# A change to a kernel

A Trainium2 kernel in Tile. Each change is traced through the code before it is run; then its result is given, and at the end why.

## The inputs

From the reference program:

~~~python
D_MODEL = 1024
BATCH = 1
SEQ = 256
DEPTH = 2
CHUNK = 64
Q_BLOCK = 128
ROPE_THETA = 10000.0
RMS_EPS = 1e-6
D_FF = 2816
DA_HEADS = 4
DA_HEAD_DIM = 64
DA_V_DIM = 2 * DA_HEAD_DIM
DA_WIDTH = DA_HEADS * DA_V_DIM
ML_HEADS = 4
ML_QK_DIM = 64
ML_V_DIM = 128
ML_WIDTH = ML_HEADS * ML_V_DIM
ML_CONV = 4
ML_QK_COLS = 2 * ML_HEADS * ML_QK_DIM
MIX_WIDTH = DA_WIDTH + ML_WIDTH
COLS = (DA_HEADS * 2 * DA_HEAD_DIM, DA_HEADS * 2 * DA_HEAD_DIM, DA_WIDTH,
        ML_QK_COLS, ML_WIDTH, ML_WIDTH, 2 * ML_HEADS)
SPLIT_IDX = tuple(int(s) for s in np.cumsum(COLS)[:-1])
IN_COLS = int(sum(COLS))
kernel_name = 'hybrid_diffattn_mlstm_macaron'
_drawn_inputs = setup_inputs
def setup_inputs(seed: int = 0) -> dict:
    key = jax.random.key(seed)
    ks = jax.random.split(key, 13)
    f32 = jnp.float32
    x = jax.random.normal(ks[0], (BATCH, SEQ, D_MODEL), f32)
    ffn_w_in = jax.random.normal(ks[1], (DEPTH, 2, D_MODEL, 2 * D_FF), f32) * D_MODEL ** -0.5
    ffn_w_out = jax.random.normal(ks[2], (DEPTH, 2, D_FF, D_MODEL), f32) * D_FF ** -0.5
    norm_gains = 1.0 + 0.05 * jax.random.normal(ks[3], (DEPTH, 6, D_MODEL), f32)
    mix_w_in = jax.random.normal(ks[4], (DEPTH, D_MODEL, IN_COLS), f32) * D_MODEL ** -0.5
    mix_w_out = jax.random.normal(ks[5], (DEPTH, MIX_WIDTH, D_MODEL), f32) * MIX_WIDTH ** -0.5
    da_lambda = 0.1 * jax.random.normal(ks[6], (DEPTH, 4, DA_HEAD_DIM), f32)
    da_subln_g = 1.0 + 0.05 * jax.random.normal(ks[7], (DEPTH, DA_V_DIM), f32)
    ml_conv_w = jax.random.normal(ks[8], (DEPTH, ML_CONV, ML_QK_COLS), f32) * ML_CONV ** -0.5
    ml_conv_b = 0.01 * jax.random.normal(ks[9], (DEPTH, ML_QK_COLS), f32)
    ml_gate_b = jnp.concatenate([
        0.1 * jax.random.normal(ks[10], (DEPTH, ML_HEADS), f32),
        jax.random.uniform(ks[11], (DEPTH, ML_HEADS), f32, minval=3.0, maxval=6.0)], axis=-1)
    ml_norm_g = 1.0 + 0.05 * jax.random.normal(ks[12], (DEPTH, ML_V_DIM), f32)
    return {'x': x, 'ffn_w_in': ffn_w_in, 'ffn_w_out': ffn_w_out, 'norm_gains': norm_gains,
            'mix_w_in': mix_w_in, 'mix_w_out': mix_w_out, 'da_lambda': da_lambda,
            'da_subln_g': da_subln_g, 'ml_conv_w': ml_conv_w, 'ml_conv_b': ml_conv_b,
            'ml_gate_b': ml_gate_b, 'ml_norm_g': ml_norm_g}
def setup_inputs(seed=0):
    import zlib
    import numpy as np
    out = dict(_drawn_inputs(seed))
    spreads = {}
    factors = {'ml_conv_b': 7.249}
    for name, (base, spread) in spreads.items():
        noise = np.random.default_rng([zlib.crc32(name.encode()), seed]).standard_normal(out[name].shape)
        drawn = base * np.exp(spread * noise) if base else spread * noise
        out[name] = __import__('jax').numpy.asarray(drawn.astype(out[name].dtype))
    for name, factor in factors.items():
        out[name] = (out[name] * factor).astype(out[name].dtype)
    return out
~~~

## The kernel

This version passes the check below. Parts that the changes do not touch are left out, as marked.

~~~python
import math
import numpy as np
import concourse.bass as bass
from concourse import mybir
F32 = mybir.dt.float32
F32R = mybir.dt.float32r
AF = mybir.ActivationFunctionType
ALU = mybir.AluOpType
AX = mybir.AxisListType
PSUM = bass.MemoryType.PSUM
P = 128
D = 1024
S = 256
NT = S // P
L = 2
DFF = 2816
NC_FF = DFF // 256
KT = D // P
CH = 64
EPS = 1e-6
BIG = -1.0e30
PIECES_FFN = 3 * NC_FF
MIX_GROUPS = (1536, 0, 512, 1024, 2048, 2560)
PIECES_MIX = 2 * len(MIX_GROUPS) + 4
PIECES_LAYER = 2 * PIECES_FFN + PIECES_MIX
def _lam_init(l):
    return 0.8 - 0.6 * math.exp(-0.3 * l)
def _pack(inp):
    f32 = np.float32
# ... lines 30 to 33 left out
    w = np.empty((L * PIECES_LAYER, P, 2048), f32)
    def ffn(at, l, f):
        a = w_in[l, f].reshape(2, 4, P, 2, NC_FF, 256)
        a = a.transpose(4, 0, 2, 1, 3, 5).reshape(NC_FF, 2, P, 2048)
        b = w_out[l, f].reshape(NC_FF, 2, P, D).transpose(0, 2, 1, 3).reshape(NC_FF, P, 2048)
        order = [a[0, 0], a[0, 1]]
        for c in range(1, NC_FF):
            order += [a[c, 0], a[c, 1], b[c - 1]]
        for piece in order + [b[NC_FF - 1]]:
            w[at] = piece
            at += 1
    for l in range(L):
        at = l * PIECES_LAYER
        ffn(at, l, 0)
        at += PIECES_FFN
        for n, lo in enumerate(MIX_GROUPS):
# ... lines 50 to 71 left out
    rope = np.stack([np.concatenate([cos, cos], 1), np.concatenate([-sin, sin], 1)])
# ... lines 73 to 75 left out
    first = (np.arange(S) % CH == 0)
    scan = np.stack([np.where(first, 0.0, 1.0), np.where(first, BIG, 0.0)]).astype(f32)
    arrays["ident"] = np.eye(P, dtype=f32)
    arrays["rope"] = np.ascontiguousarray(rope.reshape(2, NT, P, 64).transpose(2, 0, 1, 3).reshape(P, 256))
    arrays["mask"] = mask
    arrays["scan"] = np.ascontiguousarray(np.broadcast_to(scan.reshape(1, 512), (4, 512)))
    return arrays
class _Trunk:
    def __init__(self, tc, a, out, pools):
        self.tc, self.nc, self.a, self.out = tc, tc.nc, a, out
        self.const, self.wr, self.wl, self.wh, self.tr, self.k2, self.k4, self.ded, self.hp, self.sm, self.ps = pools
        self.piece_at = 0
        self.loaded = []
        self.n = 0
        self.turns = []
    def name(self, s):
        self.n += 1
        return f"{s}_{self.n}"
    TAGS = {"kT": ("kT", 1), "kwn": ("kwn", 2), "aT0": ("aT0", 1), "aT1": ("aT1", 1)}
    for _n in ("nat", "ra", "rb", "tmp", "y", "so", "xg"):
        TAGS[_n] = ("ev", 4)
    def t2(self, nm, shape=(P, 512), dt=F32):
        tag, bufs = self.TAGS.get(nm, ("k2", 4))
        return self.k2.tile(list(shape), dt, tag=tag, bufs=bufs, name=self.name(nm))
    def t4(self, nm, shape):
        return self.k4.tile(list(shape), F32, tag="k4", name=self.name(nm))
    def small(self, nm, shape, bufs=None):
        return self.sm.tile(list(shape), F32, tag=nm, name=self.name(nm))
    def bank(self, tag, shape=(P, 512)):
        return self.ps.tile(list(shape), F32, tag=tag, name=self.name(tag))
    def bank_pin(self):
        return self.ps.tile([P, 512], F32, tag="pin", bufs=2, name=self.name("pin"))
    def bank_tr(self, shape=(P, 512)):
        return self.ps.tile(list(shape), F32, tag="ptr", bufs=2, name=self.name("ptr"))
    def bank_bk(self, shape=(P, 512)):
        return self.ps.tile(list(shape), F32, tag="bk", bufs=4, name=self.name("bk"))
    def constants(self):
        nc, a = self.nc, self.a
        def ld(name, shape, src=None, eng=None):
            t = self.const.tile(shape, F32, name="c_" + name)
            (eng or nc.scalar).dma_start(t, a[name] if src is None else src)
            return t
        self.ident = ld("ident", [P, P])
        self.gpre = ld("gpre", [P, L * 3 * KT])
    def constants_mix(self):
        nc, a = self.nc, self.a
        def ld(name, shape, src=None):
            t = self.const.tile(shape, F32, name="c_" + name)
            nc.gpsimd.dma_start(t, a[name] if src is None else src)
            return t
        self.wg = ld("wg", [P, L, KT, 8])
        self.rope = ld("rope", [P, 2, NT, 64])
        self.convw = ld("convw", [P, L, 4, 4])
        self.convb = ld("convb", [P, L, 4])
        self.scan = ld("scan", [4, 2, S])
        self.gda = ld("gda", [P, L, P], a["gda"].partition_broadcast(P))
        self.gml = ld("gml", [P, L, P], a["gml"].partition_broadcast(P))
        self.gateb = ld("gateb", [P, L, 8], a["gateb"].partition_broadcast(P))
        for l in range(L):
            nc.gpsimd.tensor_scalar(self.gda[:, l, :], self.gda[:, l, :], 1.0 - _lam_init(l), None, op0=ALU.mult)
        nc.gpsimd.tensor_scalar(self.gml, self.gml, 0.5, None, op0=ALU.mult)
        self.wgh = self.const.tile([P, L, KT, 8], F32R, name="c_wgh")
        self.wgl = self.const.tile([P, L, KT, 8], F32R, name="c_wgl")
        nc.scalar.activation(self.wgh, self.wg, AF.Copy)
        nc.vector.tensor_tensor(self.wgl, self.wg, self.wgh.bitcast(F32), op=ALU.subtract)
        mraw = self.t2("mraw", (P, P))
        nc.gpsimd.dma_start(mraw, a["mask"])
        self.mask = self.const.tile([P, P], F32R, name="c_mask")
        self.identr = self.const.tile([P, P], F32R, name="c_identr")
        nc.scalar.activation(self.mask, mraw, AF.Copy)
        nc.scalar.activation(self.identr, self.ident, AF.Copy)
        lamv = self.t2("lamv", (P, L, 4, 64))
        nc.gpsimd.dma_start(lamv.rearrange("p l a b -> p l (a b)"), a["lam"].partition_broadcast(P))
        prod = self.t2("lamp", (P, L, 2, 64))
        nc.vector.tensor_tensor(prod, lamv[:, :, 0::2, :], lamv[:, :, 1::2, :], op=ALU.mult)
        sums = self.const.tile([P, L, 2], F32, name="c_lams")
        nc.vector.tensor_reduce(sums, prod, axis=AX.X, op=ALU.add)
        self.lamsum = sums
        self.neglam = self.const.tile([P, L], F32, name="c_neglam")
        self.ones4 = self.const.tile([4, P], F32, name="c_ones4")
        nc.gpsimd.memset(self.ones4, 1.0)
        self.hotp = self.const.tile([4, 2, P], F32, name="c_hotp")
        nc.vector.tensor_copy(self.hotp.rearrange("p a (b d) -> p (a b) d", b=2),
                              self.ident[0:4, 0:4].unsqueeze(2).broadcast_to([4, 4, 64]))
        self.qz = self.ded.tile([P, 2, 2, S], F32, name="qz")
        self.qd = self.ded.tile([P, 2, 2, S], F32, name="qd")
        self.vx = self.ded.tile([P, NT, 4, P + 1], F32, name="vx")
        self.wt = self.ded.tile([P, 2, 512], F32, name="wt")
        nc.gpsimd.memset(self.qz, 0.0)
        nc.gpsimd.memset(self.qd, 0.0)
        nc.gpsimd.memset(self.vx, 1.0)
    def after(self, ins, others):
        for o in others:
            self.tc.add_manual_dep(ins.ins, o.ins.name, mybir.DependencyInfo(
                mybir.DependencyClass.NoSync, mybir.DependencyReason.DATA), reason="turn")
    def piece(self):
        nc, i = self.nc, self.piece_at
        self.piece_at += 1
        raw = self.wr.tile([P, 2, 1024], F32, tag="wr", name=f"wr_{i}")
        nc.sync.dma_start(raw.rearrange("p a b -> p (a b)"), self.a["w"][i])
        parts = []
        for j in range(2):
            lo = self.wl.tile([P, 1024], F32R, tag="wl", name=f"wl_{i}_{j}")
            hi = self.wh.tile([P, 1024], F32R, tag="wh", name=f"wh_{i}_{j}")
            ia = nc.scalar.activation(hi, raw[:, j, :], AF.Copy)
            iv = nc.vector.tensor_tensor(lo, raw[:, j, :], hi.bitcast(F32), op=ALU.subtract)
            if self.turns:
                for oa, ov in self.turns.pop(0):
                    self.after(ia, [oa] if oa else [])
                    self.after(iv, [ov] if ov else [])
            parts.append((hi, lo))
        return parts
    @staticmethod
    def cols(piece, k):
        c = slice((k % 2) * 512, (k % 2) * 512 + 512)
        hi, lo = piece[k // 2]
        return hi[:, c], lo[:, c]
    def mm3(self, ps, xh, xl, wh, wl, start, stop):
        mm = self.nc.tensor.matmul
        mm(ps, xh, wh, start=start, stop=False)
        mm(ps, xh, wl, start=False, stop=False)
        mm(ps, xl, wh, start=False, stop=stop)
    def rsqrt(self, ss, width=1):
        r = self.small(f"rs{width}", (P, width))
        self.nc.gpsimd.tensor_tensor(r, ss, self.half[:, :width], op=ALU.pow)
        return r
    def prenorm(self, t, gi, ops=None):
        nc, x = self.nc, self.x[t]
        halves = []
        for hf in range(2):
            ptr = self.bank_tr((P, 4, P))
            for k in range(4):
                nc.tensor.transpose(ptr[:, k, :], x[:, (4 * hf + k) * P:(4 * hf + k + 1) * P], self.ident)
            xg = self.t2("xg", (P, 4, P))
            gcol = self.gpre[:, gi * KT + 4 * hf:gi * KT + 4 * hf + 4].unsqueeze(2).broadcast_to([P, 4, P])
            nc.vector.tensor_tensor(xg, ptr, gcol, op=ALU.mult)
            th = self.tr.tile([P, 4, P], F32R, tag="th", name=self.name("th"))
            tl = self.tr.tile([P, 4, P], F32R, tag="tl", name=self.name("tl"))
            ia = nc.scalar.activation(th, xg, AF.Copy)
            iv = nc.vector.tensor_tensor(tl, xg, th.bitcast(F32), op=ALU.subtract)
            halves.append((th, tl))
        ss = self.small("ss", (P, 1))
        sq = nc.scalar.activation(self.junk, x, AF.Square, scale=1.0 / 32, accum_out=ss)
        self.after(sq, [ia])
        self.last = (ia, iv)
        nc.vector.tensor_scalar(ss, ss, EPS, None, op0=ALU.add)
        return halves, self.rsqrt(ss)
    def load_gpost(self, gi):
        g = self.const.tile([P, D], F32, tag="gpost", bufs=1, name=self.name("gpost"))
        self.nc.scalar.dma_start(g, self.a["gpost"][gi].partition_broadcast(P))
        return g
    def postnorm(self, t, po, g, half):
        nc, x = self.nc, self.x[t]
        ss = self.small("ssp", (P, 2))
        for hf in range(2):
            nc.scalar.activation(self.junk[:, 0:512], po[hf], AF.Square, scale=1.0 / (16 if half else 32),
                                 accum_out=ss[:, hf:hf + 1])
        s1 = self.small("s1", (P, 1))
        nc.vector.scalar_tensor_tensor(s1, ss[:, 0:1], EPS * (4 if half else 1), ss[:, 1:2],
                                       op0=ALU.add, op1=ALU.add)
        r = self.rsqrt(s1)
        for hf in range(2):
            c = slice(hf * 512, hf * 512 + 512)
            tmp = self.t2("tmp")
            nc.vector.scalar_tensor_tensor(tmp, po[hf], r, g[:, c], op0=ALU.mult, op1=ALU.mult)
            nc.vector.tensor_tensor(x[:, c], x[:, c], tmp, op=ALU.add)
    def ffn_evac(self, t, pin, r):
        nc = self.nc
        sil = self.t2("sil", (P, 256))
        nc.scalar.activation(sil, pin[:, 0:256], AF.Silu, scale=r)
        h = self.t2("h", (P, 256))
        nc.vector.scalar_tensor_tensor(h, pin[:, 256:512], r, sil, op0=ALU.mult, op1=ALU.mult)
        ptr = self.bank_tr((P, 2, P))
        for k in range(2):
            nc.tensor.transpose(ptr[:, k, :], h[:, k * P:(k + 1) * P], self.ident)
        hh = self.hp.tile([P, 2, P], F32R, tag="hh", name=self.name("hh"))
        hl = self.hp.tile([P, 2, P], F32R, tag="hl", name=self.name("hl"))
        nc.scalar.activation(hh, ptr, AF.Copy)
        nc.vector.tensor_tensor(hl, ptr, hh.bitcast(F32), op=ALU.subtract)
        return hh, hl
    def ffn(self, pre, gi_post):
        xT, r = pre
        g = self.load_gpost(gi_post)
        po = [None, None]
        def in_piece(t, kh, pin, w):
            xh, xl = xT[t][kh]
            for k in range(4):
                self.mm3(pin, xh[:, k, :], xl[:, k, :], *self.cols(w, k),
                         start=kh == 0 and k == 0, stop=kh == 1 and k == 3)
        def in_chunk(c):
            w0, w1 = self.piece(), self.piece()
            pins = [self.bank_pin() for _ in range(NT)]
            h = []
            if c == 0:
                for t in range(NT):
                    in_piece(t, 0, pins[t], w0)
                    in_piece(t, 1, pins[t], w1)
            else:
                for w, kh in ((w0, 0), (w1, 1)):
                    for t in range(NT):
                        in_piece(t, kh, pins[t], w)
            for t in range(NT):
                h.append(self.ffn_evac(t, pins[t], r[t]))
            return h
        def out_part(c, t, hf, h, wo, order=(0, 1)):
            hh, hl = h[t]
            for k in range(2):
                self.mm3(po[t][hf], hh[:, k, :], hl[:, k, :], *self.cols(wo, 2 * k + hf),
                         start=c == 0 and k == 0, stop=c == NC_FF - 1 and k == 1)
        pend = []
        for c in range(NC_FF):
            h = in_chunk(c)
            if c:
                pend[-1][2] = self.piece()
            pend.append([c, h, None])
            if c == 1:
                for t in range(NT):
                    po[t] = [self.bank_bk() for _ in range(2)]
            if 1 <= c < NC_FF - 1:
                cc, h, wo = pend.pop(0)
                for t in range(NT):
                    for hf in range(2):
                        out_part(cc, t, hf, h, wo)
        pend[-1][2] = self.piece()
        for t in range(NT):
            for hf in range(2):
                for cc, h, wo in pend:
                    out_part(cc, t, hf, h, wo)
            yield t, po[t], g
    def mixer(self, pre, gi_post):
        gpost = self.load_gpost(gi_post)
        m = _Mixer(self, pre, gi_post // 3)
        pins = m.project(True)
        m.gate_products()
        m.conv_inputs(pins)
        m.conv()
        pins = m.project()
        m.qT = self.t4("qT", (P, 4, S))
        for t in range(NT):
            m.rope(pins[t], t, m.qT, 0.125)
        m.gates()
        m.weighted_qk()
        pins = m.project()
        m.kTa = self.t4("kTa", (P, 4, S))
        for t in range(NT):
            m.rope(pins[t], t, m.kTa, 1.0)
        m.intra_weights()
        pins = m.project()
        m.values_da(pins)
        m.softmax()
        pins = m.project()
        m.values_ml(pins)
        m.attend()
        m.state()
        pins = m.project()
        m.outputs_ml(pins)
        ws = [self.piece() for _ in range(4)]
        po = [[self.bank_bk() for _ in range(2)] for _ in range(NT)]
        def outp(t, part, hf):
            for k in range(4):
                yh, yl = m.yT[t][part]
                self.mm3(po[t][hf], yh[:, k, :], yl[:, k, :], *self.cols(ws[2 * part + k // 2], 2 * (k % 2) + hf),
                         start=part == 0 and k == 0, stop=part == 1 and k == 3)
        for t in range(NT):
            for hf in range(2):
                outp(t, 0, hf)
        for t in range(NT):
            for hf in range(2):
                outp(t, 1, hf)
            yield t, po[t], gpost
    def lambdas(self):
        nc = self.nc
        nc.scalar.activation(self.lamsum, self.lamsum, AF.Exp)
        for i in range(L):
            n = self.neglam[:, i:i + 1]
            nc.vector.tensor_tensor(n, self.lamsum[:, i, 1:2], self.lamsum[:, i, 0:1], op=ALU.subtract)
            nc.vector.tensor_scalar(n, n, -_lam_init(i), None, op0=ALU.add)
class _Mixer:
    def __init__(self, tr, pre, l):
        self.tr, self.l = tr, l
        self.xT, self.r = pre
        self.yT = [[None, None] for _ in range(NT)]
        self.evacs = []
        nc = tr.nc
        self.T, self.mm, self.act = nc.tensor.transpose, nc.tensor.matmul, nc.scalar.activation
        self.stt, self.tt = nc.vector.scalar_tensor_tensor, nc.vector.tensor_tensor
        self.ts = nc.vector.tensor_scalar
    def project(self, first=False):
        tr = self.tr
        if len(self.evacs) >= 2:
            tr.turns = [[], self.evacs[-2], self.evacs[-2], self.evacs[-2]]
        ws = [tr.piece(), tr.piece()]
        self.evacs.append([])
        pins = [tr.bank_pin() for _ in range(NT)]
        for t, kh in ((0, 0), (0, 1), (1, 0), (1, 1)) if first else ((0, 0), (1, 0), (0, 1), (1, 1)):
            xh, xl = self.xT[t][kh]
            for k in range(4):
                tr.mm3(pins[t], xh[:, k, :], xl[:, k, :], *tr.cols(ws[kh], k),
                       start=kh == 0 and k == 0, stop=kh == 1 and k == 3)
        return pins
    def transposed(self, a, tag="ptr"):
        ptr = self.tr.bank_tr((P, 4, P)) if tag == "ptr" else self.tr.bank_bk((P, 4, P))
        for b in range(4):
            self.T(ptr[:, b, :], a[:, b * P:(b + 1) * P], self.tr.ident)
        return ptr
    def hilo(self, ptr):
        th = self.tr.tr.tile([P, 4, P], F32R, tag="th", name=self.tr.name("yh"))
        tl = self.tr.tr.tile([P, 4, P], F32R, tag="tl", name=self.tr.name("yl"))
        self.act(th, ptr, AF.Copy)
        self.tt(tl, ptr, th.bitcast(F32), op=ALU.subtract)
        return th, tl
    def conv_inputs(self, pins):
        tr = self.tr
        self.xpad = tr.t4("xpad", (P, 4, S + 3))
        tr.nc.gpsimd.memset(self.xpad[:, :, 0:3], 0.0)
        for t in range(NT):
            nat = tr.t2("nat")
            with tr.tc.high_priority():
                self.evacs[-1].append((self.act(nat, pins[t], AF.Copy, scale=self.r[t]), None))
            self.act(self.xpad[:, :, 3 + t * P:3 + (t + 1) * P], self.transposed(nat), AF.Copy)
    def conv(self):
        tr, l = self.tr, self.l
        conv = tr.t4("conv", (P, 4, S))
        for b in range(4):
            self.act(conv[:, b, :], self.xpad[:, b, 0:S], AF.Identity, scale=tr.convw[:, l, b, 0:1],
                     bias=tr.convb[:, l, b:b + 1])
            for j in range(1, 4):
                self.stt(conv[:, b, :], self.xpad[:, b, j:j + S], tr.convw[:, l, b, j:j + 1], conv[:, b, :],
                         op0=ALU.mult, op1=ALU.add)
        for hh in range(2):
            rows = slice(hh * 64, hh * 64 + 64)
            self.act(tr.qz[rows, :, hh, :], conv[rows, 0:2, :], AF.Silu)
        self.kT = tr.t2("kT", (P, 2, S))
        self.silu = self.act(self.kT, conv[:, 2:4, :], AF.Silu)
    def gate_products(self):
        tr, l, mm = self.tr, self.l, self.mm
        pgt = tr.bank_bk((8, NT, P))
        for t in range(NT):
            for kt in range(KT):
                xh, xl = (v[:, kt % 4, :] for v in self.xT[t][kt // 4])
                wh, wl = tr.wgh[:, l, kt, :], tr.wgl[:, l, kt, :]
                mm(pgt[:, t, :], wh, xh, start=kt == 0, stop=False)
                mm(pgt[:, t, :], wh, xl, start=False, stop=False)
                mm(pgt[:, t, :], wl, xh, start=False, stop=kt == KT - 1)
        gT = tr.t2("gT", (8, NT, P))
        self.act(gT, pgt, AF.Copy)
        pg = tr.bank_bk((P, NT, 8))
        self.gn = tr.small("gn", (P, NT, 8))
        for t in range(NT):
            self.T(pg[:, t, :], gT[:, t, :], tr.ident[0:8, 0:8])
        for t in range(NT):
            self.stt(self.gn[:, t, :], pg[:, t, :], self.r[t], tr.gateb[:, l, :], op0=ALU.mult, op1=ALU.add)
    def gates(self):
        tr, nc, act, stt, tt, T = self.tr, self.tr.nc, self.act, self.stt, self.tt, self.T
        gn = self.gn
        lg = tr.small("lg", (P, NT, 4))
        act(lg, gn[:, :, 4:8], AF.Abs)
        table = nc.scalar.preload_act_table_set("natural_log_exp_and_others")
        tr.after(table, [self.silu])
        tr.after(act(lg, lg, AF.Exp, scale=-1.0), [table])
        act(lg, lg, AF.Ln, bias=1.0)
        if self.l == 0:
            tr.lambdas()
        stt(lg, gn[:, :, 4:8], 0.0, lg, op0=ALU.min, op1=ALU.subtract)
        ptg = tr.bank_bk((4, 2, S))
        for t in range(NT):
            T(ptg[:, 0, t * P:(t + 1) * P], gn[:, t, 0:4], tr.ident)
            T(ptg[:, 1, t * P:(t + 1) * P], lg[:, t, :], tr.ident)
        gt = tr.t4("gt", (4, 4, S))
        bc, u, cm, M = (gt[:, i, :] for i in range(4))
        nc.vector.tensor_tensor_scan(bc, tr.scan[:, 0, :], ptg[:, 1, :], 0.0, op0=ALU.mult, op1=ALU.add)
        tt(u, ptg[:, 0, :], bc, op=ALU.subtract)
        nc.vector.tensor_tensor_scan(cm, tr.scan[:, 1, :], u, 0.0, op0=ALU.add, op1=ALU.max)
        mp = tr.small("mp", (4, 4))
        nc.vector.memset(mp[:, 0:1], 0.0)
        for c in range(3):
            last = c * CH + CH - 1
            stt(mp[:, c + 1:c + 2], cm[:, last:last + 1], mp[:, c:c + 1], bc[:, last:last + 1],
                op0=ALU.max, op1=ALU.add)
        def c4(ap):
            return ap.rearrange("p (c j) -> p c j", c=4)
        mpb = mp.unsqueeze(2).broadcast_to([4, 4, CH])
        tt(c4(M), c4(cm), mpb, op=ALU.max)
        ex = tr.t4("ex", (4, 3, S))
        tt(c4(ex[:, 0, :]), mpb, c4(M), op=ALU.subtract)
        tt(c4(ex[:, 1, :]), c4(u), c4(M)[:, :, CH - 1:CH].broadcast_to([4, 4, CH]), op=ALU.subtract)
        stt(ex[:, 2, :], bc, -1.0, M, op0=ALU.mult, op1=ALU.subtract)
        act(ex, ex, AF.Exp)
        nc.vector.memset(ex[:, 0, 0:CH], 0.0)
        self.u, self.M, self.ex = u, M, ex
    def weighted_qk(self):
        tr, nc = self.tr, self.tr.nc
        pdb = tr.bank_bk((P, 2, S))
        for pr in range(2):
            self.mm(pdb[:, pr, :], tr.hotp[:, pr, :], self.ex[:, 0, :], start=True, stop=True)
        ptn = tr.bank_bk((P, 2, NT, 4))
        for i in range(2):
            for t in range(NT):
                self.T(ptn[:, i, t, :], self.ex[:, 1 + i, t * P:(t + 1) * P], tr.ident[0:4, 0:4])
        self.wem = tr.small("wem", (P, 2, NT, 4))
        nc.vector.tensor_copy(self.wem, ptn)
        for hh in range(2):
            rows = slice(hh * 64, hh * 64 + 64)
            self.stt(tr.qd[rows, :, hh, :], tr.qz[rows, :, hh, :], 0.125, pdb[rows], op0=ALU.mult, op1=ALU.mult)
        self.dcy = tr.small("dcy", (P, 2, 4))
        nc.vector.tensor_copy(self.dcy, pdb.rearrange("p a (c j) -> p a c j", c=4)[:, :, :, CH - 1])
        ptk = tr.bank_bk((P, NT, 2, P))
        self.kwn = []
        for t in range(NT):
            for pr in range(2):
                self.T(ptk[:, t, pr, :], self.kT[:, pr, t * P:(t + 1) * P], tr.ident)
        for t in range(NT):
            kw = tr.t2("kwn", (P, 4, 64))
            self.tt(kw, ptk[:, t].rearrange("p a (h d) -> p (a h) d", h=2),
                    self.wem[:, 0, t, :].unsqueeze(2).broadcast_to([P, 4, 64]), op=ALU.mult)
            self.kwn.append(kw)
    def intra_weights(self):
        tr, mm = self.tr, self.mm
        hot4 = tr.ident[0:4, 0:4].unsqueeze(2).broadcast_to([4, 4, P])
        for t in range(NT):
# ... lines 496 to 507 left out
            self.stt(tr.wt[:, t, :], pss.rearrange("p h j -> p (h j)"), 0.125, eE, op0=ALU.mult, op1=ALU.mult)
    def rope(self, pin, t, dst, scale):
        tr, stt = self.tr, self.stt
        v = pin.rearrange("p (g d) -> p g d", g=8)
        a, b = tr.t2("ra"), tr.t2("rb")
        a8 = a.rearrange("p (g d) -> p g d", g=8)
        b8 = b.rearrange("p (g d) -> p g d", g=8)
        with tr.tc.high_priority():
            stt(a8, v, self.r[t], tr.rope[:, 0, t, :].unsqueeze(1).broadcast_to([P, 8, 64]),
                op0=ALU.mult, op1=ALU.mult)
            for lo, hi in ((0, 32), (32, 0)):
                sn = tr.rope[:, 1, t, lo:lo + 32].unsqueeze(1).broadcast_to([P, 8, 32])
                last = stt(b8[:, :, lo:lo + 32], v[:, :, hi:hi + 32], self.r[t], sn, op0=ALU.mult, op1=ALU.mult)
            self.evacs[-1].append((None, last))
            self.tt(a, a, b, op=ALU.add)
        self.act(dst[:, :, t * P:(t + 1) * P], self.transposed(a), AF.Copy, scale=scale)
    def values_da(self, pins):
        self.vd = self.tr.t4("vd", (P, NT, 512))
        for t in range(NT):
            with self.tr.tc.high_priority():
                self.evacs[-1].append((self.act(self.vd[:, t, :], pins[t], AF.Copy, scale=self.r[t]), None))
    def softmax(self):
        tr, nc, l = self.tr, self.tr.nc, self.l
        self.lsum = []
        self.aT = [tr.t2("aT0", (P, 1, 4, P)), tr.t2("aT1", (P, 2, 4, P))]
        for t in range(NT):
# ... lines 534 to 538 left out
            for h0 in range(0, 4, nh):
# ... lines 540 to 558 left out
                for h in range(nh):
# ... lines 560 to 563 left out
                    else:
                        ptb = tr.bank_tr((P, 2, P))
                        for kt in range(2):
                            self.T(ptb[:, kt, :], p[:, 0, kt * P:(kt + 1) * P], tr.ident)
                        self.act(self.aT[1][:, :, hd, :], ptb, AF.Copy)
                if t == 0:
                    self.act(self.aT[0][:, 0], pta, AF.Copy)
            self.lsum.append(lsum)
    def attend(self):
        tr, l = self.tr, self.l
        for t in range(NT):
            po = tr.bank_bk((P, 4, P))
            for h in range(4):
                for kt in range(t + 1):
                    self.mm(po[:, h, :], self.aT[t][:, kt, h, :], self.vd[:, kt, h * P:(h + 1) * P],
                            start=kt == 0, stop=kt == t)
            ss = tr.small("ssa", (P, 4))
            for h in range(4):
                self.act(tr.junk[:, 0:P], po[:, h, :], AF.Square, scale=2.0 ** -3.5, accum_out=ss[:, h:h + 1])
            l2 = tr.small("l2", (P, 4))
            self.tt(l2, self.lsum[t][:, 0, :], self.lsum[t][:, 0, :], op=ALU.mult)
            self.stt(ss, l2, EPS, ss, op0=ALU.mult, op1=ALU.add)
            sc = tr.rsqrt(ss, 4)
            y = tr.t2("y")
            for h in range(4):
                self.stt(y[:, h * P:(h + 1) * P], po[:, h, :], sc[:, h:h + 1], tr.gda[:, l, :],
                         op0=ALU.mult, op1=ALU.mult)
            self.yT[t][0] = self.hilo(self.transposed(y))
    def values_ml(self, pins):
        vx = self.tr.vx
        for t in range(NT):
            with self.tr.tc.high_priority():
                self.evacs[-1].append((self.act(vx[:, t, :, 0:P], pins[t].rearrange("p (h e) -> p h e", h=4),
                                                AF.Copy, scale=self.r[t]), None))
    def state(self):
        tr, nc, mm, vx = self.tr, self.tr.nc, self.mm, self.tr.vx
        C = [None]
# ... lines 601 to 615 left out
        self.num = []
        for t in range(NT):
            num = [tr.bank_bk((P, 2, P + 1)) for _ in range(2)]
            for pr in range(2):
                for hh in range(2):
                    h = 2 * pr + hh
                    mm(num[pr][:, hh, :], tr.wt[:, t, h * P:(h + 1) * P], vx[:, t, h, :], start=True, stop=False)
                    if t == 0:
                        mm(num[pr][:, hh, :], tr.qd[:, pr, hh, 0:P], C[1][:, pr, :], start=False, stop=True)
                    else:
                        for c in (2, 3):
                            mm(num[pr][(c - 2) * 64:(c - 1) * 64, hh, :], tr.qd[:, pr, hh, c * CH:(c + 1) * CH],
                               C[c][:, pr, :], start=False, stop=True)
            self.num.append(num)
    def outputs_ml(self, pins):
        tr, l, act, tt = self.tr, self.l, self.act, self.tt
        for t in range(NT):
            num = self.num[t]
            ss = tr.small("ssm", (P, 4))
            dm = tr.small("dm", (P, 4))
            for h in range(4):
                act(tr.junk[:, 0:P], num[h // 2][:, h % 2, 0:P], AF.Square, scale=2.0 ** -3.5,
                    accum_out=ss[:, h:h + 1])
            for pr in range(2):
                act(dm[:, 2 * pr:2 * pr + 2], num[pr][:, :, P], AF.Abs)
            tt(dm, dm, self.wem[:, 1, t, :], op=ALU.max)
            tt(dm, dm, dm, op=ALU.mult)
            self.stt(ss, dm, EPS, ss, op0=ALU.mult, op1=ALU.add)
            self.ts(ss, ss, 1e-37, 1e37, op0=ALU.max, op1=ALU.min)
            sc = tr.rsqrt(ss, 4)
            rh = tr.small("rhalf", (P, 1))
            self.ts(rh, self.r[t], 0.5, None, op0=ALU.mult)
            so = tr.t2("so")
            act(so, pins[t], AF.Tanh, scale=rh)
            so4 = so.rearrange("p (h e) -> p h e", h=4)
            self.stt(so4, so4, 1.0, tr.gml[:, l, :].unsqueeze(1).broadcast_to([P, 4, P]), op0=ALU.add, op1=ALU.mult)
            y = tr.t2("y")
            for h in range(4):
                self.stt(y[:, h * P:(h + 1) * P], num[h // 2][:, h % 2, 0:P], sc[:, h:h + 1], so4[:, h, :],
                         op0=ALU.mult, op1=ALU.mult)
            self.yT[t][1] = self.hilo(self.transposed(y))
def _trunk(tc, a, out, phases=3 * L):
    nc = tc.nc
    import contextlib
    with contextlib.ExitStack() as st:
        def pool(name, bufs, **kw):
            return st.enter_context(tc.tile_pool(name=name, bufs=bufs, **kw))
        pools = (pool("const", 1), pool("wr", 3), pool("wl", 7), pool("wh", 7), pool("tr", 6), pool("k2", 10), pool("k4", 6),
                 pool("ded", 1), pool("hp", 4), pool("sm", 2), pool("ps", 1, space=PSUM))
        tr = _Trunk(tc, a, out, pools)
        tr.x = []
        for t in range(NT):
            xt = tr.const.tile([P, D], F32, name=f"x{t}")
            nc.sync.dma_start(xt, a["x"][t])
            tr.x.append(xt)
        tr.constants()
        tr.junk = tr.const.tile([P, D], mybir.dt.bfloat16, name="c_junk")
        tr.half = tr.const.tile([P, 16], F32, name="c_half")
        nc.gpsimd.memset(tr.half, -0.5)
        xT, r = [], []
        for t in range(NT):
            h, rr = tr.prenorm(t, 0)
            xT.append(h)
            r.append(rr)
        for ph in range(phases):
            if ph == 0:
                tr.constants_mix()
            body = tr.ffn if ph % 3 != 1 else tr.mixer
            nxt = ([], [])
            lasts = []
            for t, po, g in body((xT, r), ph):
                tr.postnorm(t, po, g, ph % 3 != 1)
                if ph + 1 < phases:
                    h, rr = tr.prenorm(t, ph + 1)
                    lasts.append(tr.last)
                    nxt[0].append(h)
                    nxt[1].append(rr)
                else:
                    for hf in range(2):
                        c = slice(hf * 512, hf * 512 + 512)
                        nc.sync.dma_start(out[t][:, c], tr.x[t][:, c])
            xT, r = nxt
            if lasts:
                tr.turns = [[], [], [], lasts[:1]] + [lasts[1:]] * 7
def kernel(**inputs):
    import concourse.bacc as bacc
    import concourse.tile as tile
    from concourse.bass_utils import run_bass_kernel_spmd
    nc = bacc.Bacc("TRN2", target_bir_lowering=False, num_devices=1)
    arrays, aps = {}, {}
    for name, v in _pack(inputs).items():
        arrays[f"in_{name}_dram"] = v
        aps[name] = nc.dram_tensor(f"in_{name}_dram", v.shape, mybir.dt.from_np(v.dtype), kind="ExternalInput").ap()
    out = nc.dram_tensor("out_0_dram", (NT, P, D), F32, kind="ExternalOutput").ap()
    with tile.TileContext(nc, schedule_with_timeline_sim=True) as tc:
        _trunk(tc, aps, out)
    res = run_bass_kernel_spmd(nc, [arrays], core_ids=[0])
    return res.results[0]["out_0_dram"].reshape(1, S, D)
~~~

## The check

Each version is built for the chip and then run in the instruction-level simulator with its race detector on. The run must end, and the outputs must be finite and agree with the reference within bounds. A version can fail by a data race, a semaphore race, a deadlock, NaN or inf, wrong values, a read of memory that it has not written, or a refusal by the build. The simulator fills memory that was never written with NaN and refuses most reads of bytes that still belong to an earlier tile. Tile gives a tile its slot at its first write; tiles of one tag take their slots in the order in which the code first writes them, while other ready work may be reordered; a deadlock over slots is found when the kernel is built.

## Change 1, to the kernel above

~~~diff
--- before.py
+++ after.py
@@ -1,3 +1,4 @@
+import contextlib
 import math
 import numpy as np
 import concourse.bass as bass
@@ -19,6 +20,7 @@
 CH = 64
 EPS = 1e-6
 BIG = -1.0e30
+DEFER = 3
 PIECES_FFN = 3 * NC_FF
 MIX_GROUPS = (1536, 0, 512, 1024, 2048, 2560)
 PIECES_MIX = 2 * len(MIX_GROUPS) + 4
@@ -88,6 +90,8 @@
         self.loaded = []
         self.n = 0
         self.turns = []
+        self.halves = 0
+        self.lend = True
     def name(self, s):
         self.n += 1
         return f"{s}_{self.n}"
@@ -101,6 +105,8 @@
         return self.k4.tile(list(shape), F32, tag="k4", name=self.name(nm))
     def small(self, nm, shape, bufs=None):
         return self.sm.tile(list(shape), F32, tag=nm, name=self.name(nm))
+    def junk_tile(self, n=512):
+        return self.k2.tile([P, n], mybir.dt.bfloat16, tag="junk", bufs=2, name=self.name("junk"))
     def bank(self, tag, shape=(P, 512)):
         return self.ps.tile(list(shape), F32, tag=tag, name=self.name(tag))
     def bank_pin(self):
@@ -175,8 +181,13 @@
         nc.sync.dma_start(raw.rearrange("p a b -> p (a b)"), self.a["w"][i])
         parts = []
         for j in range(2):
-            lo = self.wl.tile([P, 1024], F32R, tag="wl", name=f"wl_{i}_{j}")
-            hi = self.wh.tile([P, 1024], F32R, tag="wh", name=f"wh_{i}_{j}")
+            if self.lend and self.halves % 10 in (2, 5, 8):
+                lo = self.k4.tile([P, 1024], F32R, tag="k4", name=f"wl_{i}_{j}")
+                hi = self.k4.tile([P, 1024], F32R, tag="k4", name=f"wh_{i}_{j}")
+            else:
+                lo = self.wl.tile([P, 1024], F32R, tag="wl", name=f"wl_{i}_{j}")
+                hi = self.wh.tile([P, 1024], F32R, tag="wh", name=f"wh_{i}_{j}")
+            self.halves += 1
             ia = nc.scalar.activation(hi, raw[:, j, :], AF.Copy)
             iv = nc.vector.tensor_tensor(lo, raw[:, j, :], hi.bitcast(F32), op=ALU.subtract)
             if self.turns:
@@ -228,7 +239,7 @@
         nc, x = self.nc, self.x[t]
         ss = self.small("ssp", (P, 2))
         for hf in range(2):
-            nc.scalar.activation(self.junk[:, 0:512], po[hf], AF.Square, scale=1.0 / (16 if half else 32),
+            nc.scalar.activation(self.junk_tile(), po[hf], AF.Square, scale=1.0 / (16 if half else 32),
                                  accum_out=ss[:, hf:hf + 1])
         s1 = self.small("s1", (P, 1))
         nc.vector.scalar_tensor_tensor(s1, ss[:, 0:1], EPS * (4 if half else 1), ss[:, 1:2],
@@ -239,6 +250,45 @@
             tmp = self.t2("tmp")
             nc.vector.scalar_tensor_tensor(tmp, po[hf], r, g[:, c], op0=ALU.mult, op1=ALU.mult)
             nc.vector.tensor_tensor(x[:, c], x[:, c], tmp, op=ALU.add)
+    def run(self, phases):
+        xT, r, last = [], [], []
+        def enter(t, ph):
+            h, rr = self.prenorm(t, ph)
+            xT.append(h)
+            r.append(rr)
+            last.append(self.last)
+        region = contextlib.ExitStack()
+        enter(0, 0)
+        for ph in range(phases):
+            half = ph % 3 != 1
+            now = (xT, r)
+            seen = 0
+            self.turns = [[], [], [], [], last[:1], last[:1]]
+            for step in (self.ffn if half else self.mixer)(now, ph):
+                if step == "second":
+                    enter(1, ph)
+                    self.turns = [last[1:]] * 6
+                elif step == "running":
+                    region.close()
+                    if ph == 0:
+                        self.constants_mix()
+                elif step == "ending":
+                    region.enter_context(self.tc.manual_schedule(engines={mybir.EngineType.PE}))
+                elif step == "next":
+                    if ph + 1 < phases:
+                        xT, r, last = [], [], []
+                        enter(0, ph + 1)
+                    else:
+                        self.store(0)
+                else:
+                    self.postnorm(seen, step[1], step[2], half)
+                    seen += 1
+        region.close()
+        self.store(1)
+    def store(self, t):
+        for hf in range(2):
+            c = slice(hf * 512, hf * 512 + 512)
+            self.nc.sync.dma_start(self.out[t][:, c], self.x[t][:, c])
     def ffn_evac(self, t, pin, r):
         nc = self.nc
         sil = self.t2("sil", (P, 256))
@@ -256,63 +306,99 @@
     def ffn(self, pre, gi_post):
         xT, r = pre
         g = self.load_gpost(gi_post)
-        po = [None, None]
         def in_piece(t, kh, pin, w):
             xh, xl = xT[t][kh]
             for k in range(4):
                 self.mm3(pin, xh[:, k, :], xl[:, k, :], *self.cols(w, k),
                          start=kh == 0 and k == 0, stop=kh == 1 and k == 3)
-        def in_chunk(c):
-            w0, w1 = self.piece(), self.piece()
+        def out_part(c, t, h, wo):
+            hh, hl = h[t]
+            for hf in range(2):
+                for k in range(2):
+                    self.mm3(po[t][hf], hh[:, k, :], hl[:, k, :], *self.cols(wo, 2 * k + hf),
+                             start=c == 0 and k == 0, stop=c == NC_FF - 1 and k == 1)
+        w0 = [self.piece(), self.piece()]
+        w1 = [self.piece()]
+        pa, pa1 = self.bank_pin(), self.bank_pin()
+        in_piece(0, 0, pa, w0[0])
+        in_piece(0, 1, pa, w0[1])
+        in_piece(0, 0, pa1, w1[0])
+        ha = self.ffn_evac(0, pa, r[0])
+        yield "second"
+        pb = self.bank_pin()
+        in_piece(1, 0, pb, w0[0])
+        in_piece(1, 1, pb, w0[1])
+        yield "running"
+        w1.append(self.piece())
+        in_piece(0, 1, pa1, w1[1])
+        hb = self.ffn_evac(1, pb, r[1])
+        pend = [(0, [ha, hb], self.piece())]
+        pb1 = self.bank_pin()
+        ha1 = self.ffn_evac(0, pa1, r[0])
+        in_piece(1, 0, pb1, w1[0])
+        in_piece(1, 1, pb1, w1[1])
+        po = [[self.bank_bk() for _ in range(2)] for _ in range(NT)]
+        for t in range(NT):
+            out_part(0, t, *pend[0][1:])
+        pend = []
+        h = [ha1, self.ffn_evac(1, pb1, r[1])]
+        for c in range(2, NC_FF):
+            ws = [self.piece(), self.piece()]
+            pend.append((c - 1, h, self.piece()))
             pins = [self.bank_pin() for _ in range(NT)]
-            h = []
-            if c == 0:
+            for kh in range(2):
                 for t in range(NT):
-                    in_piece(t, 0, pins[t], w0)
-                    in_piece(t, 1, pins[t], w1)
-            else:
-                for w, kh in ((w0, 0), (w1, 1)):
-                    for t in range(NT):
-                        in_piece(t, kh, pins[t], w)
-            for t in range(NT):
-                h.append(self.ffn_evac(t, pins[t], r[t]))
-            return h
-        def out_part(c, t, hf, h, wo, order=(0, 1)):
-            hh, hl = h[t]
-            for k in range(2):
-                self.mm3(po[t][hf], hh[:, k, :], hl[:, k, :], *self.cols(wo, 2 * k + hf),
-                         start=c == 0 and k == 0, stop=c == NC_FF - 1 and k == 1)
-        pend = []
-        for c in range(NC_FF):
-            h = in_chunk(c)
-            if c:
-                pend[-1][2] = self.piece()
-            pend.append([c, h, None])
-            if c == 1:
+                    in_piece(t, kh, pins[t], ws[kh])
+            if c == NC_FF - 1:
+                break
+            h = [self.ffn_evac(t, pins[t], r[t]) for t in range(NT)]
+            if len(pend) == DEFER - 1:
+                cc, hc, wo = pend.pop(0)
                 for t in range(NT):
-                    po[t] = [self.bank_bk() for _ in range(2)]
-            if 1 <= c < NC_FF - 1:
-                cc, h, wo = pend.pop(0)
-                for t in range(NT):
-                    for hf in range(2):
-                        out_part(cc, t, hf, h, wo)
-        pend[-1][2] = self.piece()
-        for t in range(NT):
-            for hf in range(2):
-                for cc, h, wo in pend:
-                    out_part(cc, t, hf, h, wo)
-            yield t, po[t], g
+                    out_part(cc, t, hc, wo)
+        yield "ending"
+        h = [self.ffn_evac(0, pins[0], r[0]), None]
+        pend.append((c, h, self.piece()))
+        out_part(pend[0][0], 0, *pend[0][1:])
+        h[1] = self.ffn_evac(1, pins[1], r[1])
+        for p in pend[1:]:
+            out_part(p[0], 0, *p[1:])
+        yield "done", po[0], g
+        for p in pend[:-1]:
+            out_part(p[0], 1, *p[1:])
+        yield "next"
+        out_part(pend[-1][0], 1, *pend[-1][1:])
+        yield "done", po[1], g
     def mixer(self, pre, gi_post):
         gpost = self.load_gpost(gi_post)
         m = _Mixer(self, pre, gi_post // 3)
-        pins = m.project(True)
-        m.gate_products()
-        m.conv_inputs(pins)
+        ws = [self.piece(), self.piece()]
+        self.lend = False
+        ws1 = [self.piece()]
+        pins, pins1 = [self.bank_pin()], [self.bank_pin()]
+        m.part(0, 0, pins[0], ws[0])
+        m.part(0, 1, pins[0], ws[1])
+        m.gate_part(0)
+        m.part(0, 0, pins1[0], ws1[0])
+        m.conv_input(0, pins[0])
+        yield "second"
+        pins.append(self.bank_pin())
+        m.part(1, 0, pins[1], ws[0])
+        m.part(1, 1, pins[1], ws[1])
+        m.gate_part(1)
+        yield "running"
+        m.conv_input(1, pins[1])
+        ws1.append(self.piece())
+        pins1.append(self.bank_pin())
+        m.part(0, 1, pins1[0], ws1[1])
+        m.part(1, 0, pins1[1], ws1[0])
+        m.part(1, 1, pins1[1], ws1[1])
+        m.gate_inputs()
         m.conv()
-        pins = m.project()
         m.qT = self.t4("qT", (P, 4, S))
-        for t in range(NT):
-            m.rope(pins[t], t, m.qT, 0.125)
+        m.evacs.append([])
+        for t in range(NT):
+            m.rope(pins1[t], t, m.qT, 0.125)
         m.gates()
         m.weighted_qk()
         pins = m.project()
@@ -329,6 +415,7 @@
         m.state()
         pins = m.project()
         m.outputs_ml(pins)
+        self.lend = True
         ws = [self.piece() for _ in range(4)]
         po = [[self.bank_bk() for _ in range(2)] for _ in range(NT)]
         def outp(t, part, hf):
@@ -336,13 +423,17 @@
                 yh, yl = m.yT[t][part]
                 self.mm3(po[t][hf], yh[:, k, :], yl[:, k, :], *self.cols(ws[2 * part + k // 2], 2 * (k % 2) + hf),
                          start=part == 0 and k == 0, stop=part == 1 and k == 3)
-        for t in range(NT):
+        yield "ending"
+        for part in range(2):
             for hf in range(2):
-                outp(t, 0, hf)
-        for t in range(NT):
-            for hf in range(2):
-                outp(t, 1, hf)
-            yield t, po[t], gpost
+                outp(0, part, hf)
+        yield "done", po[0], gpost
+        for hf in range(2):
+            outp(1, 0, hf)
+        yield "next"
+        for hf in range(2):
+            outp(1, 1, hf)
+        yield "done", po[1], gpost
     def lambdas(self):
         nc = self.nc
         nc.scalar.activation(self.lamsum, self.lamsum, AF.Exp)
@@ -360,18 +451,20 @@
         self.T, self.mm, self.act = nc.tensor.transpose, nc.tensor.matmul, nc.scalar.activation
         self.stt, self.tt = nc.vector.scalar_tensor_tensor, nc.vector.tensor_tensor
         self.ts = nc.vector.tensor_scalar
-    def project(self, first=False):
+    def part(self, t, kh, pin, w):
+        xh, xl = self.xT[t][kh]
+        for k in range(4):
+            self.tr.mm3(pin, xh[:, k, :], xl[:, k, :], *self.tr.cols(w, k),
+                        start=kh == 0 and k == 0, stop=kh == 1 and k == 3)
+    def project(self):
         tr = self.tr
-        if len(self.evacs) >= 2:
-            tr.turns = [[], self.evacs[-2], self.evacs[-2], self.evacs[-2]]
+        tr.turns = [[], self.evacs[-2], self.evacs[-2], self.evacs[-2]]
         ws = [tr.piece(), tr.piece()]
         self.evacs.append([])
         pins = [tr.bank_pin() for _ in range(NT)]
-        for t, kh in ((0, 0), (0, 1), (1, 0), (1, 1)) if first else ((0, 0), (1, 0), (0, 1), (1, 1)):
-            xh, xl = self.xT[t][kh]
-            for k in range(4):
-                tr.mm3(pins[t], xh[:, k, :], xl[:, k, :], *tr.cols(ws[kh], k),
-                       start=kh == 0 and k == 0, stop=kh == 1 and k == 3)
+        for kh in range(2):
+            for t in range(NT):
+                self.part(t, kh, pins[t], ws[kh])
         return pins
     def transposed(self, a, tag="ptr"):
         ptr = self.tr.bank_tr((P, 4, P)) if tag == "ptr" else self.tr.bank_bk((P, 4, P))
@@ -384,15 +477,16 @@
         self.act(th, ptr, AF.Copy)
         self.tt(tl, ptr, th.bitcast(F32), op=ALU.subtract)
         return th, tl
-    def conv_inputs(self, pins):
+    def conv_input(self, t, pin):
         tr = self.tr
-        self.xpad = tr.t4("xpad", (P, 4, S + 3))
-        tr.nc.gpsimd.memset(self.xpad[:, :, 0:3], 0.0)
-        for t in range(NT):
-            nat = tr.t2("nat")
-            with tr.tc.high_priority():
-                self.evacs[-1].append((self.act(nat, pins[t], AF.Copy, scale=self.r[t]), None))
-            self.act(self.xpad[:, :, 3 + t * P:3 + (t + 1) * P], self.transposed(nat), AF.Copy)
+        if t == 0:
+            self.xpad = tr.t4("xpad", (P, 4, S + 3))
+            tr.nc.gpsimd.memset(self.xpad[:, :, 0:3], 0.0)
+            self.evacs.append([])
+        nat = tr.t2("nat")
+        with tr.tc.high_priority():
+            self.evacs[-1].append((self.act(nat, pin, AF.Copy, scale=self.r[t]), None))
+        self.act(self.xpad[:, :, 3 + t * P:3 + (t + 1) * P], self.transposed(nat), AF.Copy)
     def conv(self):
         tr, l = self.tr, self.l
         conv = tr.t4("conv", (P, 4, S))
@@ -407,18 +501,20 @@
             self.act(tr.qz[rows, :, hh, :], conv[rows, 0:2, :], AF.Silu)
         self.kT = tr.t2("kT", (P, 2, S))
         self.silu = self.act(self.kT, conv[:, 2:4, :], AF.Silu)
-    def gate_products(self):
+    def gate_part(self, t):
         tr, l, mm = self.tr, self.l, self.mm
-        pgt = tr.bank_bk((8, NT, P))
-        for t in range(NT):
-            for kt in range(KT):
-                xh, xl = (v[:, kt % 4, :] for v in self.xT[t][kt // 4])
-                wh, wl = tr.wgh[:, l, kt, :], tr.wgl[:, l, kt, :]
-                mm(pgt[:, t, :], wh, xh, start=kt == 0, stop=False)
-                mm(pgt[:, t, :], wh, xl, start=False, stop=False)
-                mm(pgt[:, t, :], wl, xh, start=False, stop=kt == KT - 1)
+        if t == 0:
+            self.pgt = tr.bank_bk((8, NT, P))
+        for kt in range(KT):
+            xh, xl = (v[:, kt % 4, :] for v in self.xT[t][kt // 4])
+            wh, wl = tr.wgh[:, l, kt, :], tr.wgl[:, l, kt, :]
+            mm(self.pgt[:, t, :], wh, xh, start=kt == 0, stop=False)
+            mm(self.pgt[:, t, :], wh, xl, start=False, stop=False)
+            mm(self.pgt[:, t, :], wl, xh, start=False, stop=kt == KT - 1)
+    def gate_inputs(self):
+        tr, l = self.tr, self.l
         gT = tr.t2("gT", (8, NT, P))
-        self.act(gT, pgt, AF.Copy)
+        self.act(gT, self.pgt, AF.Copy)
         pg = tr.bank_bk((P, NT, 8))
         self.gn = tr.small("gn", (P, NT, 8))
         for t in range(NT):
@@ -579,7 +675,7 @@
                             start=kt == 0, stop=kt == t)
             ss = tr.small("ssa", (P, 4))
             for h in range(4):
-                self.act(tr.junk[:, 0:P], po[:, h, :], AF.Square, scale=2.0 ** -3.5, accum_out=ss[:, h:h + 1])
+                self.act(tr.junk_tile(P), po[:, h, :], AF.Square, scale=2.0 ** -3.5, accum_out=ss[:, h:h + 1])
             l2 = tr.small("l2", (P, 4))
             self.tt(l2, self.lsum[t][:, 0, :], self.lsum[t][:, 0, :], op=ALU.mult)
             self.stt(ss, l2, EPS, ss, op0=ALU.mult, op1=ALU.add)
@@ -634,7 +730,7 @@
             ss = tr.small("ssm", (P, 4))
             dm = tr.small("dm", (P, 4))
             for h in range(4):
-                act(tr.junk[:, 0:P], num[h // 2][:, h % 2, 0:P], AF.Square, scale=2.0 ** -3.5,
+                act(tr.junk_tile(P), num[h // 2][:, h % 2, 0:P], AF.Square, scale=2.0 ** -3.5,
                     accum_out=ss[:, h:h + 1])
             for pr in range(2):
                 act(dm[:, 2 * pr:2 * pr + 2], num[pr][:, :, P], AF.Abs)
@@ -656,7 +752,6 @@
             self.yT[t][1] = self.hilo(self.transposed(y))
 def _trunk(tc, a, out, phases=3 * L):
     nc = tc.nc
-    import contextlib
     with contextlib.ExitStack() as st:
         def pool(name, bufs, **kw):
             return st.enter_context(tc.tile_pool(name=name, bufs=bufs, **kw))
@@ -672,31 +767,7 @@
         tr.junk = tr.const.tile([P, D], mybir.dt.bfloat16, name="c_junk")
         tr.half = tr.const.tile([P, 16], F32, name="c_half")
         nc.gpsimd.memset(tr.half, -0.5)
-        xT, r = [], []
-        for t in range(NT):
-            h, rr = tr.prenorm(t, 0)
-            xT.append(h)
-            r.append(rr)
-        for ph in range(phases):
-            if ph == 0:
-                tr.constants_mix()
-            body = tr.ffn if ph % 3 != 1 else tr.mixer
-            nxt = ([], [])
-            lasts = []
-            for t, po, g in body((xT, r), ph):
-                tr.postnorm(t, po, g, ph % 3 != 1)
-                if ph + 1 < phases:
-                    h, rr = tr.prenorm(t, ph + 1)
-                    lasts.append(tr.last)
-                    nxt[0].append(h)
-                    nxt[1].append(rr)
-                else:
-                    for hf in range(2):
-                        c = slice(hf * 512, hf * 512 + 512)
-                        nc.sync.dma_start(out[t][:, c], tr.x[t][:, c])
-            xT, r = nxt
-            if lasts:
-                tr.turns = [[], [], [], lasts[:1]] + [lasts[1:]] * 7
+        tr.run(phases)
 def kernel(**inputs):
     import concourse.bacc as bacc
     import concourse.tile as tile
~~~

### Trace

1. The diff in order.
 - Imports, `DEFER = 3`, `halves`, `lend`: Python state.
 - `junk_tile`: new tag "junk" in pool k2, 2 slots, bf16.
 - `piece`: halves with `halves % 10 in (2, 5, 8)` go to tag "k4" while `lend` holds; the others stay on wl/wh.
 - `postnorm`, `attend`, `outputs_ml`: Square output goes to junk tiles.
 - `run`/`store`: new driver with steps "second", "running", "ending", "next", "done", and a PE `manual_schedule` region.
 - `ffn`: chunks 0 and 1 unrolled over pin banks; products deferred; po banks on bk.
 - `mixer`: two projections unrolled by token tile; `lend` is switched off, later on.
 - `part`, `project`, `conv_input`, `gate_part`, `gate_inputs`: splits of older methods; pgt is a bk bank.
 - `_trunk`: calls `tr.run(phases)`.

2. Does the piece order still match `_pack`? The FFN packing is a00, a01, then a[c,0], a[c,1], b[c-1], and finally b10. The new code takes two pieces for `w0`, one for `w1`, `w1.append`, then `self.piece()` for chunk 0: a00, a01, a10, a11, b0. Trip c=2 takes a20, a21, b1; c=10 takes a10's pair and b9; the ending takes b10. That is 33 pieces. The mixer takes 2 + 1 + 1 + four `project` calls of 2 + 4 = 16 = `PIECES_MIX`. The streams agree.

3. Are all eleven chunks added to `po` once? Chunk 0 goes directly with `start`, after which `pend = []`. At c=2 pend holds [1], so nothing pops. At c=3 it is [1,2] and 1 pops; at c=9 it is [7,8] and 7 pops. At c=10 it is [8,9] and the loop breaks. The ending appends 10. Tile 0 receives 8, then 9 and 10 from `pend[1:]`; tile 1 receives 8 and 9 from `pend[:-1]`, then 10. `stop` falls on 10 for both. `h[1]` is filled into the same list that the tuple holds, before tile 1 reads it.

4. Do the lists in `run` name the right tiles? `now = (xT, r)` passes the list objects; "second" appends entry 1 to those same objects before `in_piece(1, ...)`. At "next" the names are rebound to new lists, while the generator keeps its old ones. `seen` is 0, then 1, so each postnorm gets its own x. `store(0)` follows postnorm(0), and `store(1)` follows the loop.

5. Pin banks, two slots. `pa`, `pa1`, `pb`, `pb1` are first written in that order. `pb` waits for `ffn_evac(0, pa)`, whose transposes precede it. `pb1` needs pb or pa1 evacuated, and both evacuations are emitted before its first matmul. In the mixer `pins[1]` waits for the `nat` activation of `pins[0]`, emitted in `conv_input(0)`; `pins1[1]` waits for `conv_input(1)`. None needs a later matmul.

6. Can hp (4 slots each of hh, hl) lock up under fixed PE order? At "ending", h8 and h9 of both tiles hold four. PE order is: transposes of h10 tile 0; products 8 for tile 0, freeing one slot; transposes of h10 tile 1; products 9 for tile 0, freeing another; products 10 for tile 0. The h10 tile 0 copy takes the first freed slot and tile 1 the next. The PE never stands on a product whose hh needs a later PE instruction. In the loop at c=3, evacuating h3 waits for products 1, which need only h1, b1 and po.

7. ptr, two slots. h10 tile 1 may hold one until its copy finishes; `prenorm` at "next" takes two in turn, each freed by a DVE multiply. No holder waits for PE work behind those transposes.

8. Weight slots: 7 own + 3 lent pairs cover any ten consecutive halves. The ending needs b8, a[10,0], a[10,1], b9, b10 together: five pieces, ten halves, exactly fitting. The start of an FFN needs a00 to b0, again ten, while older pieces are freed by tile 1 products ahead in PE order. With `lend` off, `ws1[1]` may wait for `ws`, which `part(1, ...)` frees after `enter(1)`; that prenorm needs no `ws1[1]`. The final four mixer pieces are eight consecutive halves, at least two of them lent, so at most six need the seven own slots.

9. k4, six slots. At mixer entry `ws` lends at most two pairs, four slots, then comes xpad. `conv` follows after `part(1, ...)` frees the lent ones. At the end, lent pieces wait for gt, ex, vd and similar; their printed readers precede. Softmax and state are partly left out; their tiles do not depend on the output weights in any printed line.

10. tr tags, six slots each of th and tl. Mixer: four of xT plus `yT[t][0]` makes six; `yT[t][1]` comes after the last `project` frees xT; the next tile 0 takes two more: six. FFN: four plus next tile 0 is six, and tile 1's two reuse old ones.

11. `rs1` has two slots and holds r for a phase. postnorm(0) takes r[0]'s slot after `ffn_evac(0, pins[0])`; next r[0] takes r[1]'s after `ffn_evac(1, ...)`, both emitted earlier. postnorm(1) reuses postnorm(0)'s, and next r[1] follows it. gpost (one slot) reloads after postnorm(1).

12. `pgt` holds two accumulation groups in one bank. As the Trainium skill's PSUM page states, a first matmul clears bits of the bank, not data, harming only an open group. `gate_part(0)` ends with its stop before `gate_part(1)` starts, in PE order. At mixer entry its bank comes from `po[0]`, read by postnorm(0), so the PE's wait there ends.

13. Turn lists: the first six entries are popped by three pieces; entries 4 and 5 order a10's halves after prenorm(0). `[last[1:]] * 6` orders later casts after prenorm(1), which needs none of them. `evacs[-2]` in the first `project` is the conv_input list, holding two entries, as formerly. No backward edge appears.

14. `constants_mix` moves to the first "running", before the mixer's first read of wgh, rope or qz. Its k2 tiles mraw, lamv and prod are freed by operations on their own inputs.

15. Space in bytes: const about 24568, wr 24576, wl + wh 57344, tr 24576, k2 tags 26624, k4 24864, ded 16416, hp 8192: 207160. Junk adds 2048: 209208, plus small tiles, against about 212,800. Softmax and state could enlarge a tag, so the total is not closed.

16. Junk operands are legal: [P,512] against `po[hf]`, [P,128] against one head, ACT writing bf16 to SBUF, never read. Prenorm keeps `self.junk`.

17. No fault follows from the printed lines. The riskiest new access is the hh write for h10 tile 1 inside the fixed PE order, closed by `out_part(p[0], 0, *p[1:])` freeing h9 tile 0 ahead of any product that reads it. What remains open is the exact behaviour of `manual_schedule` and the narrow space margin. The forecast is a pass, with deadlock or a build refusal as the residual risks.

Verdict before the run: it passes the check (chance of passing: 75 in 100).

### Result

The version passed the check.

## Why change 1 passed

A near version deadlocked:

~~~text
DeadlockException: Deadlock detected!
Tile gpost_369_2823 (needed by I-2824, InstDMACopy from kernel.py::236) is waiting for a slot of tag 'gpost' of pool 'const' (bufs=1); all of that tag's slots are held by gpost_185_1651.
Tile wr_51_2845 (needed by I-2846, InstDMACopy from kernel.py::181) is waiting for a slot of tag 'wr' of pool 'wr' (bufs=3); all of that tag's slots are held by wr_48_2654, wr_49_2825, wr_50_2835.
Tile wh_48_1_2661 (needed by I-2662, InstActivation from kernel.py::191) is waiting for a slot of tag 'wh' of pool 'wh' (bufs=7); all of that tag's slots are held by wh_45_0_2627, wh_45_1_2631, wh_46_0_2637, wh_46_1_2641, wh_47_0_2647, wh_47_1_2651, wh_48_0_2657.
[cut]
~~~

From that version to this one:

~~~diff
--- before.py
+++ after.py
@@ -416,4 +416,5 @@
         pins = m.project()
         m.outputs_ml(pins)
+        self.lend = True
         ws = [self.piece() for _ in range(4)]
         po = [[self.bank_bk() for _ in range(2)] for _ in range(NT)]
@@ -433,5 +434,4 @@
         for hf in range(2):
             outp(1, 1, hf)
-        self.lend = True
         yield "done", po[1], gpost
     def lambdas(self):
~~~

The place where it could most easily break is the mixer's ending. `for part in range(2)` runs all of tile 0 first, so at `outp(0, 1, hf)`, which reads `ws[2]` and `ws[3]`, all four pieces of `ws` are held, eight halves. `ws[0]` and `ws[1]` are read again only later, by `outp(1, 0, hf)`. At `yield "ending"` the driver enters `manual_schedule` on the PE, so that order is likely fixed. All eight halves must therefore be resident, while the wl and wh tags have seven slots each.

`self.lend = True` before `ws = [self.piece() for _ in range(4)]` closes this. In the first layer these are pieces 45 to 48, halves 90 to 97; 92 and 95 go to k4 and six remain on wl/wh. In the second layer they are pieces 127 to 130, halves 254 to 261; 255 and 258 are lent, again six.

In the near version lending resumes after the last `outp`. The message shows exactly this: `wh_48_1_2661` waits while wh_45_0 to wh_48_0 hold all seven slots. `wr_51_2845` and `gpost_369_2823` are likely consequences: wr_48 stays uncast in its second half, and the old gpost waits for the last postnorm. The slot counts come from the code, the holders from the message.

On a chip. No chip run of this version is shown, and a pass in the simulator leaves that open.

The trace in hindsight. Step 8 decided it: "at most six need the seven own slots" recounts correctly for both layers and is what the near version violates, although step 17 ranked the h10 write in the FFN as riskiest. Step 8 overcounts in two other places: the two input pieces of chunk 10 are last read before the ending, and a00 and a01 are last read by `in_piece(1, ...)`, not together with b0, so neither place in the FFN needs ten halves at once; its conclusion that they fit still holds. The piece counts of 33 and 16, the pend trips and the byte sum of 207160, then 209208 with junk, recount. The pass settles, for this build, the open space margin of step 15 and the doubt about `manual_schedule` in step 17. Steps 9 and 15 rested partly on softmax and state, which are left out.

To carry over. When a change fixes the PE order so that one token tile consumes every weight piece before the other tile frees any, count all simultaneously live halves against the tag's slots, including where a flag that lends extra slots is switched back on.
